# A change to a kernel

A Trainium2 kernel in raw Bass. Each change is traced through the code before it is run; then its result is given, and at the end why.

## The inputs

From the reference program:

~~~python
D_MODEL = 1024
BATCH = 1
SEQ = 1024
DEPTH = 1
DEC_BATCH = 8
DEC_SEQ = 4
PAST_LEN = 8192
PAGE_SIZE = 128
MIX_WIDTH = (3 * D_MODEL) // 2
GROUP_WIDTH = MIX_WIDTH // 3
RET_HEADS = 4
RET_DK = GROUP_WIDTH // RET_HEADS
RET_DV = GROUP_WIDTH // RET_HEADS
RET_CHUNK = 128
LRU_WIDTH = GROUP_WIDTH
LRU_BLOCKS = 8
LRU_BLOCK_W = LRU_WIDTH // LRU_BLOCKS
LRU_C = 8.0
CONV_W = 4
SWA_HEADS = 4
SWA_KV_HEADS = 2
SWA_GROUP = SWA_HEADS // SWA_KV_HEADS
SWA_HEAD_DIM = GROUP_WIDTH // SWA_HEADS
WINDOW = 128
NORM_EPS = 1e-6
NEG_INF = -1e30
SPLIT_SIZES = (RET_HEADS * RET_DK, RET_HEADS * RET_DK, RET_HEADS * RET_DV, RET_HEADS * RET_DV,
               LRU_WIDTH, LRU_WIDTH,
               SWA_HEADS * SWA_HEAD_DIM, SWA_KV_HEADS * SWA_HEAD_DIM, SWA_KV_HEADS * SWA_HEAD_DIM,
               SWA_HEADS * SWA_HEAD_DIM)
IN_WIDTH = sum(SPLIT_SIZES)
SPLIT_IDX = tuple(sum(SPLIT_SIZES[:i + 1]) for i in range(len(SPLIT_SIZES) - 1))
_drawn_inputs = setup_inputs
def setup_inputs(seed: int = 0) -> dict:
    key = jax.random.key(seed)
    ks = jax.random.split(key, 24)
    f32 = jnp.float32
    nrm = lambda k, shape: jax.random.normal(k, shape, dtype=f32)
    u = jax.random.uniform(ks[19], (DEPTH, LRU_WIDTH), dtype=f32, minval=0.9, maxval=0.999)
    p = jnp.power(u, 1.0 / LRU_C)
    lru_lambda = jnp.log(p) - jnp.log1p(-p)
    return {
        'x_prompt': nrm(ks[0], (BATCH, SEQ, D_MODEL)),
        'x_sample': nrm(ks[1], (DEC_BATCH, DEC_SEQ, D_MODEL)),
        'state_ret': 0.5 * nrm(ks[2], (DEPTH, DEC_BATCH, RET_HEADS, RET_DK, RET_DV)),
        'state_lru': 0.5 * nrm(ks[3], (DEPTH, DEC_BATCH, LRU_WIDTH)),
        'state_conv': nrm(ks[4], (DEPTH, DEC_BATCH, CONV_W - 1, LRU_WIDTH)),
        'cache_swa_k': nrm(ks[5], (DEPTH, DEC_BATCH, WINDOW, SWA_KV_HEADS, SWA_HEAD_DIM)),
        'cache_swa_v': nrm(ks[6], (DEPTH, DEC_BATCH, WINDOW, SWA_KV_HEADS, SWA_HEAD_DIM)),
        'norm_g': 1.0 + 0.02 * nrm(ks[7], (DEPTH, D_MODEL)),
        'w_in': nrm(ks[8], (DEPTH, D_MODEL, IN_WIDTH)) * D_MODEL ** -0.5,
        'w_out': nrm(ks[9], (DEPTH, MIX_WIDTH, D_MODEL)) * MIX_WIDTH ** -0.5,
        'ret_norm_g': 1.0 + 0.02 * nrm(ks[10], (DEPTH, RET_HEADS * RET_DV)),
        'conv_w': nrm(ks[11], (DEPTH, CONV_W, LRU_WIDTH)) * CONV_W ** -0.5,
        'conv_b': 0.02 * nrm(ks[12], (DEPTH, LRU_WIDTH)),
        'w_rgate': nrm(ks[13], (DEPTH, LRU_BLOCKS, LRU_BLOCK_W, LRU_BLOCK_W)) * LRU_BLOCK_W ** -0.5,
        'b_rgate': 0.02 * nrm(ks[14], (DEPTH, LRU_WIDTH)),
        'w_igate': nrm(ks[15], (DEPTH, LRU_BLOCKS, LRU_BLOCK_W, LRU_BLOCK_W)) * LRU_BLOCK_W ** -0.5,
        'b_igate': 0.02 * nrm(ks[16], (DEPTH, LRU_WIDTH)),
        'lru_lambda': lru_lambda,
        'q_norm_g': 1.0 + 0.02 * nrm(ks[17], (DEPTH, SWA_HEAD_DIM)),
        'k_norm_g': 1.0 + 0.02 * nrm(ks[18], (DEPTH, SWA_HEAD_DIM)),
        'attn_sinks': nrm(ks[20], (DEPTH, SWA_HEADS)),
    }
def setup_inputs(seed=0):
    import zlib
    import numpy as np
    out = dict(_drawn_inputs(seed))
    spreads = {}
    factors = {'ret_norm_g': 23.288,
     'b_rgate': 8.0,
     'b_igate': 7.087,
     'q_norm_g': 49.637,
     'k_norm_g': 9.03,
     'attn_sinks': 64.0}
    for name, (base, spread) in spreads.items():
        noise = np.random.default_rng([zlib.crc32(name.encode()), seed]).standard_normal(out[name].shape)
        drawn = base * np.exp(spread * noise) if base else spread * noise
        out[name] = __import__('jax').numpy.asarray(drawn.astype(out[name].dtype))
    for name, factor in factors.items():
        out[name] = (out[name] * factor).astype(out[name].dtype)
    return out
~~~

## The kernel

This version passes the check below. Parts that the changes do not touch are left out, as marked.

~~~python
from contextlib import ExitStack
import numpy as np
import concourse.bass as bass
from concourse import mybir
F32 = mybir.dt.float32
F32R = mybir.dt.float32r
ALU = mybir.AluOpType
ACT = mybir.ActivationFunctionType
AX = mybir.AxisListType
P = 128
D = 1024
SEQ = 1024
DB, DS = 8, 4
NS = DB * DS
TOK = SEQ + NS
NT = SEQ // P
KD = D // P
GW = 512
H = 4
DH = GW // H
KM = 3 * GW // P
W_IN = 9 * GW
PIECES = 4
UNIT = 256
NU = W_IN // UNIT
CH = TOK // 3
# ... lines 27 to 30 left out
SCALE = DH ** -0.5
LRU_C = 8.0
AKEYS = WINDOW + NS
UNITS = [("qk", 0), ("qk", 1), ("v", 0), ("v", 1), ("qk", 2), ("qk", 3), ("gB", 0), ("xb", 0),
# ... lines 35 to 41 stand in the diff
FIRST_GROUP = [sum(n_groups(v) for v in range(u)) for u in range(NU + 1)]
GROUPS = [(u, j) for u in range(NU) for j in range(n_groups(u))]
def done(g):
    return sum(UNITS[u][0] not in TOKEN_MAJOR or j < NT for u, j in GROUPS[:g + 1])
def freed(u, j):
# ... lines 47 to 53 left out
    return "act_freed", sum(UNITS[v][0] not in ("kvC", "qC", "gA", "xb") for v, _ in GROUPS[:FIRST_GROUP[u] + j + 1])
K_ORDER = [*range(H, KM), *range(H)]
# ... lines 56 to 65 stand in the diff
    gammas = [float(1.0 - 2.0 ** (-5.0 - h)) for h in range(H)]
    with ExitStack() as ctx:
        def sb(name, shape, dt=F32, scope=ctx):
            return scope.enter_context(nc.sbuf_tensor(name, shape, dt))
# ... lines 70 to 72 left out
        h_hi = big[:, 0:KD * TOK].rearrange("p (k n) -> p k n", k=KD)
        h_lo = big[:, KD * TOK:2 * KD * TOK].rearrange("p (k n) -> p k n", k=KD)
        w_base = 2 * KD * TOK
        wsz = KD * UNIT
        def w_part(slot, part):
            a = w_base + (2 * slot + part) * wsz
            return big[:, a:a + wsz]
        def wo_part(i, part):
            a = w_base + 2 * D * i if i < 2 else (i - 2) * 2 * D if i < KM - 2 else \
                w_base + 2 * wsz + (i - KM + 2) * 2 * D
# ... lines 83 to 89 stand in the diff
        gain = sb("gain", [P, 2, DH])
        st_T = sb("st_T", [P, H, NS])
# ... lines 92 to 101 left out
        xs = [flat[:, c * KD * CH:(c + 1) * KD * CH].rearrange("p (k n) -> p k n", k=KD) for c in range(3)]
        rcol = stat[:, 42:51]
        ecol = stat[:, 51:60]
        qk = [mixed[:, 2 * H + 2 * (h % 2):2 * H + 2 * (h % 2) + 2, :] for h in range(H)]
        with ExitStack() as r:
            sb("mixed_a", [P, 3 * H, TOK], scope=r)
# ... lines 108 to 114 stand in the diff
            o_nrm = sb("o_nrm", [P, 2, P], scope=r)
            S = sb("S", [P, 2, P], scope=r)
# ... lines 117 to 155 left out
        bb = [ctx.enter_context(nc.psum_tensor(f"branch{i}", [P, 512], F32)) for i in range(5)]
        y_banks = [*bb, *(pb[(FIRST_GROUP[NU - 1] + j + 2) % 3] for j in (3, 4, 5))]
        stage = xy[:].rearrange("p a n -> p (a n)")
        wo_raw = [raw[:, 0:D], raw[:, D:2 * D], stage[:, 0:D], stage[:, D:2 * D]]
        names = """par_in ident_in ident_32_in const_in cr_in wg_in cc_in raw_in s0_in kcache_in vcache_in
# ... lines 161 to 169 stand in the diff
            k_ss k_pow kn_set kT_done kT_set q_ss q_pow qn_half qn_set qT_done qT_set
            sc_done biased sink_set mx_set ex_set pr_set pT_done pT_set av_done mix_c
            ssT_done ssT_part ssT_set ss_done smx_set sex_set spr_set spT_done
            spT_part spT_set sav_done smix_half smix_c
            mix_g m_hi_set m_lo_set y_done y_set
            chain_v chain_a chain_p""".split()
        S_ = {n: sem(n) for n in names}
# ... lines 177 to 190 left out
        def chunk_cols(c):
            return slice(c * P, c * P + tile_rows(c))
        n_stores = {}
        def x_part(c, k0, k1):
            return io["x_T"][c][:, k0 * CH:k1 * CH].rearrange("p (k n) -> p k n", k=k1 - k0)
        @block.sync
        def _(sp):
            def store(dst, src, name):
# ... lines 199 to 210 stand in the diff
                    S_["vcache_in"], 16)
            def load_x(g):
                c, f = divmod(g, KD)
                sp.dma_start(x_res[:, g % 3, :], io["x_T"][c][:, f * CH:(f + 1) * CH]).then_inc(
# ... lines 215 to 224 stand in the diff
                        S_[f"x_in{4 * c + q}"], 16)
            load_w(1)
            sp.dma_start(ident[:], io["c_ident"]).then_inc(S_["ident_in"], 16)
            sp.dma_start(ident_32[:], io["c_ident_32"]).then_inc(S_["ident_32_in"], 16)
            sp.dma_start(gain[:].rearrange("p a d -> p (a d)"), io["qk_gain"].partition_broadcast(P)).then_inc(
                S_["const_in"], 16)
            sp.dma_start(st_T[:].rearrange("p f n -> p (f n)"), io["state_T"]).then_inc(S_["const_in"], 16)
            sp.dma_start(cr[:], io["c_ret"]).then_inc(S_["cr_in"], 16)
# ... lines 233 to 237 left out
            for hd in range(H):
                if hd > 0:
                    sp.wait_ge(S_["stored_ret"], 32 * hd)
                else:
                    load_w(2)
                    load_w(3)
                    sp.wait_ge(S_["rb_set"], 5)
                sp.dma_start(s0[:], io["state_ret"][:, hd].rearrange("b d e -> d b e")).then_inc(S_["s0_in"], 16)
                for u in ((4, 5), (6,), (7,), (8,))[hd]:
                    load_w(u)
                if hd == 0:
                    for name, out in (("cache_k", "s_k"), ("cache_v", "s_v")):
# ... lines 250 to 256 stand in the diff
            sp.dma_start(wg[:].rearrange("p h n -> p (h n)"), io["w_gates"]).then_inc(S_["wg_in"], 16)
# ... lines 258 to 260 left out
            sp.dma_start(cc[:], io["c_att"][:, 0:N_CC]).then_inc(S_["cc_in"], 16)
# ... lines 262 to 309 left out
        RET_UNIT = {3: 0, 4: 1, 5: 2, 6: 3}
# ... lines 311 to 319 left out
        def att_slot(u, s):
# ... lines 321 to 325 left out
                return 1, s + 18
# ... lines 327 to 362 stand in the diff
                    pe.matmul(bb[1][:, 0:P], ones[:], ones[:], start=True, stop=True)
                for c in range(3):
                    banks = [proj_bank(2 * c), proj_bank(2 * c + 1)]
                    cols = slice(c * CH, (c + 1) * CH)
# ... lines 367 to 382 stand in the diff
                pe.wait_ge(S_["diag_set"], 1)
                pe.wait_ge(S_["held"], 1)
                for r in range(4):
                    rows = slice(32 * r, 32 * r + 32)
                    pe.matmul(bb[1 + r][:, 0:32 * NT], ones[rows, :], dgs[rows, 0:NT, :].rearrange("p t n -> p (t n)"),
                              start=True, stop=True).then_inc(S_["spread"], 1)
                pe.matmul(bb[0][:, 0:NS], ones[0:32, :], dgs[0:32, NT, :], start=True,
                          stop=True).then_inc(S_["spread"], 1)
            def group_half(u, j, half):
                g = FIRST_GROUP[u] + j
                bank = proj_bank(g)
                if half == 0:
                    if j == 0:
                        pe.wait_ge(S_["w_lo_set"], PIECES * (u + 1))
                        pe.wait_ge(S_["w_hi_set"], PIECES * (u + 1))
# ... lines 398 to 405 stand in the diff
                        n = tile_rows(j)
                        cols = chunk_cols(j)
                        w = [w_part(u % 2, i)[:, k * UNIT:(k + 1) * UNIT] for i in range(2)]
                        mm = three_pass(bank[0:n, 0:UNIT], h_hi[:, k, cols], h_lo[:, k, cols], w[0], w[1],
                                        k == 0, k == KD - 1)
                    else:
                        mt, c = j // 3, j % 3
                        cols = slice(c * CH, (c + 1) * CH)
# ... lines 414 to 416 left out
                if half == 1:
                    mm.then_inc(S_["proj_done"], 1)
            def ret_one(m):
                hd, c = divmod(m, 9)
                n, cols = tile_rows(c), chunk_cols(c)
                if c == 0:
                    pe.wait_ge(S_["act_freed"], freed(UNITS.index(("qk", hd)), 5)[1])
                if m == 0:
                    pe.wait_ge(S_["ident_in"], 16)
                if m > 0:
                    pe.wait_ge(S_["masked"], m)
                    pe.wait_ge(S_["kdec_set"], m)
                pe.matmul(bb[0][0:n, 0:n], qk[hd][:, 1, cols], qk[hd][:, 0, cols], start=True,
                          stop=True).then_inc(S_["scores_done"], 1)
                pe.transpose(bb[0][0:n, P:2 * P], qk[hd][:, 1, cols], ident[:]).then_inc(S_["kturn_done"], 1)
            def ret_two(m):
                hd, c = divmod(m, 9)
                n = tile_rows(c)
                v = v_tok[0:n, hd // 2, c, (hd % 2) * DH:(hd % 2 + 1) * DH]
                if c == 0:
                    pe.wait_ge(S_["act_freed"], freed(UNITS.index(("v", hd // 2)), 8)[1])
                pe.wait_ge(S_["masked"], m + 1)
                pe.wait_ge(S_["qdec_set"], m + 1)
# ... lines 440 to 442 left out
                if c < NT:
                    mm = pe.matmul(o[:, 0:DH], sT[:, m % 2, :], v, start=True, stop=(c == 0))
                    if c > 0:
                        pe.wait_ge(S_["s_set"], m)
# ... lines 447 to 477 stand in the diff
                    pe.wait_ge(S_["o_set"], m + 1)
                    if m > 0:
                        pe.wait_ge(S_["mix_a"], m)
                    if m == 0:
                        pe.wait_ge(S_["held"], 2)
                    pe.transpose(bb[4][:, 0:P], o_nrm[:, m % 2, :], ident[:]).then_inc(S_["oT_done"], 1)
                else:
                    pe.wait_ge(S_["o_ss"], m + 1)
                    pe.wait_ge(S_["mix_a"], m)
# ... lines 487 to 496 stand in the diff
                    pe.wait_ge(S_["wg_in"], 16)
                    pe.wait_ge(S_["mix_a"], 36)
                for c in cs:
                    for part in range(2):
                        q, rows = 2 * c + part, slice(64 * part, 64 * part + 64)
                        if q == 5:
                            pe.wait_ge(S_["gates_read"], 12 * f + 2)
# ... lines 504 to 627 left out
            def side(u, s):
                if u in RET_UNIT and s < 12:
# ... lines 630 to 634 left out
                    if s == 10:
                        ret_two_more(base + NT)
                    if s < 9:
                        ret_one(base + s)
# ... lines 639 to 645 stand in the diff
                    lru_gates(LRU_AT["last"][u, s], (2,))
# ... lines 647 to 692 left out
        def _(act):
            def w_hi(u, piece):
                if u == 0:
                    act.wait_ge(S_[f"w0_in{piece}"], 16)
                else:
                    act.wait_ge(S_["raw_in"], 16 * u)
                if u >= 2:
                    act.wait_ge(S_["proj_done"], done(FIRST_GROUP[u - 1] - 1))
                cols = w_cols(u, piece)
                act.activation(w_part(u % 2, 0)[:, cols], raw[:, cols], ACT.Copy).then_inc(S_["w_hi_set"], 1)
            def x_hi(c, k):
                for p, (k0, _) in enumerate(FIRST_PIECES if c == 0 else ((0, 2), (2, 4), (4, 6), (6, 8))):
# ... lines 705 to 711 stand in the diff
                act.activation(x, x, ACT.Square, accum_out=row_ss[0:tile_rows(t), t:t + 1]).then_inc(S_["sq_set"], 1)
            def spread_copy():
                for r in range(5):
                    act.wait_ge(S_["spread"], r + 1)
# ... lines 716 to 743 left out
            def evacuate(u, j):
# ... lines 745 to 748 left out
                if kind == "v" and j == NT:
                    bank = hold
                    act.wait_ge(S_["held"], TOKEN_UNITS.index(u) + 1)
                mt, c = (j % 2, j // 2) if u == 0 else (j // 3, j % 3)
                cols = slice(c * CH, (c + 1) * CH)
                if kind == "v":
                    n = tile_rows(j)
                    if i == 0 and j == 0:
# ... lines 757 to 762 stand in the diff
                    ins = act.activation(qk[i][:, mt, cols], bank[:, 0:CH], ACT.Copy)
                elif kind in ("gB", "gC"):
# ... lines 765 to 769 left out
                    ins = act.activation(mixed[:, row, cols], bank[:, 0:CH], ACT.Copy)
# ... lines 771 to 954 left out
            def m_high(c, piece):
# ... lines 956 to 961 left out
                if c >= 2:
                    act.wait_ge(S_["y_done"], KD * (c - 1))
                rows = M_ROWS[piece]
# ... lines 965 to 977 stand in the diff
                    x_hi(0, k)
            for k in range(KD):
# ... lines 980 to 1008 left out
        def _(dve):
            count = [0]
            def link(ins):
                count[0] += 1
                ins.then_inc(S_["chain_v"], 1)
                dve.wait_ge(S_["chain_v"], count[0])
            def w_low(u, piece):
                dve.wait_ge(S_["w_hi_set"], PIECES * u + piece + 1)
                cols = w_cols(u, piece)
                dve.tensor_tensor(w_part(u % 2, 1)[:, cols], raw[:, cols], w_part(u % 2, 0)[:, cols].bitcast(F32),
                                  ALU.subtract).then_inc(S_["w_lo_set"], 1)
# ... lines 1020 to 1026 stand in the diff
                link(dve.memset(ecol, 1.0))
                dve.wait_ge(S_["sq_set"], NT + 1)
                dve.tensor_scalar(ecol[:, 0:NT], row_ss[:, 0:NT], 1.0 / D, EPS, ALU.mult, ALU.add).then_inc(
                    S_["e9_set"], 1)
                dve.tensor_scalar(ecol[0:NS, NT:NT + 1], row_ss[0:NS, NT:NT + 1], 1.0 / D, EPS, ALU.mult,
                                  ALU.add).then_inc(S_["e9_set"], 1)
# ... lines 1033 to 1037 left out
                dve.tensor_scalar(ecol, ecol, EPS, None, ALU.mult).then_inc(S_["ecol_set"], 1)
# ... lines 1039 to 1078 left out
            def ret_mask(m):
# ... lines 1080 to 1089 left out
                dve.scalar_tensor_tensor(out=sT[0:n, m % 2, 0:n], in0=bb[0][0:n, 0:n], scalar=rcol[0:n, c:c + 1],
                                         in1=mask, op0=ALU.mult, op1=ALU.mult).then_inc(S_["masked"], 1)
                if m >= 2:
                    dve.wait_ge(S_["kv_done"], m - 1)
                if c < NT:
                    ins = dve.tensor_scalar(k_dec[:, m % 2, :], bb[0][:, P:2 * P],
# ... lines 1096 to 1105 stand in the diff
                dve.wait_ge(S_["kv_done"], m + 1)
                dve.wait_ge(S_["o_done"], m + 1)
                if c == 0:
                    if hd >= 2:
                        dve.wait_ge(S_["stored_ret"], 32 * (hd - 1))
                    ins = dve.tensor_copy(S[:, hd % 2, :], bb[3][:, 0:DH])
                elif c < NT:
# ... lines 1113 to 1125 stand in the diff
                g = par[:, PAR["ret_g"] + hd:PAR["ret_g"] + hd + 1]
                if c < NT:
                    dve.tensor_scalar(mixed[:, hd, chunk_cols(c)], bb[4][:, 0:P], g, None, ALU.mult).then_inc(
                        S_["mix_a"], 1)
                else:
# ... lines 1131 to 1138 stand in the diff
                                             in1=o_rs[:, 1, :], op0=ALU.mult, op1=ALU.mult).then_inc(
                                                 S_["mix_a"], 1)
            def softplus():
                lam = par[:, PAR["lam"]:PAR["lam"] + H]
# ... lines 1143 to 1156 left out
                link(dve.tensor_scalar(half_b[:], par[:, PAR["b_r"]:PAR["b_r"] + 2 * H], 0.5, None, ALU.mult))
# ... lines 1158 to 1314 left out
            def side(u, s):
                if s - 1 in w_at(u) and u + 1 < NU:
                    w_low(u + 1, w_at(u).index(s - 1))
                if u in RET_UNIT and s < 12:
                    base = 9 * RET_UNIT[u]
                    if s < 9:
# ... lines 1321 to 1330 stand in the diff
                    scale_diagonals()
# ... lines 1332 to 1347 left out
                if (u, s) in LRU_AT["scan"]:
# ... lines 1349 to 1355 stand in the diff
                    x_lo(0, k)
            for c in range(1, 3):
                for k in range(KD):
# ... lines 1359 to 1361 left out
            dve.wait_ge(S_["h_lo_set"], 3 * KD)
# ... lines 1363 to 1395 left out
        def _(pool):
            count = [0]
            def link(ins):
                count[0] += 1
                ins.then_inc(S_["chain_p"], 1)
                pool.wait_ge(S_["chain_p"], count[0])
# ... lines 1402 to 1405 left out
            def ret_qdec(m):
                hd, c = divmod(m, 9)
                n = tile_rows(c)
# ... lines 1409 to 1432 stand in the diff
                root(stat[:, 4 + m % 2:5 + m % 2], stat[:, 8 + m % 2:9 + m % 2], P, c).then_inc(S_["o_pow"], 1)
            def sink_column(half, t):
# ... lines 1435 to 1439 left out
                sink = par[:, PAR["sink"] + 2 * half:PAR["sink"] + 2 * half + 2]
# ... lines 1441 to 1467 left out
def constants():
    log_g = np.log1p(-np.power(2.0, -5.0 - np.arange(H)))
    i = np.arange(P)
    d = i[None, :] - i[:, None]
    cr = np.zeros((P, N_CR))
    for h in range(H):
# ... lines 1474 to 1476 left out
        t = np.arange(NS)
        same = (t[:, None] // DS) == (t[None, :] // DS)
        ds = t[None, :] - t[:, None]
        cr[:NS, C_MASKS + h * NS:C_MASKS + (h + 1) * NS] = \
# ... lines 1481 to 1487 stand in the diff
    dist = i[:, None] - k[None, :]
    for h in range(H):
        cc[:, C_BIAS + h * 2 * P:C_BIAS + (h + 1) * 2 * P] = \
            np.where((dist >= 0) & (dist < WINDOW), -slope[h] * dist, NEG)
    rows = [(b, g, s) for b in range(DB) for g in range(2) for s in range(DS)]
    for half in range(2):
# ... lines 1494 to 1502 left out
def laid_out(x):
    f = {k: np.asarray(v) for k, v in x.items()}
    base = {"qk0": 0, "v": 1024, "gA": 1536, "xb": 2048, "gB": 2560, "qC": 3072, "kC": 3584, "vC": 3840, "gC": 4096}
    w = f["w_in"][0]
    units = []
# ... lines 1508 to 1516 left out
    par = np.zeros((P, N_PAR), np.float32)
    def put(name, rows):
        par[:, PAR[name]:PAR[name] + rows.shape[0]] = rows.T
    put("ret_g", f["ret_norm_g"].reshape(H, P))
    put("conv_w", f["conv_w"].reshape(CONV * H, P))
    put("conv_b", f["conv_b"].reshape(H, P))
    b_r, b_i = f["b_rgate"].reshape(H, P), f["b_igate"].reshape(H, P)
# ... lines 1524 to 1530 stand in the diff
            par[r, PAR["sink_s"] + half] = f["attn_sinks"][0, 2 * half + r // DS % 2]
    wg = np.zeros((P, H, P), np.float32)
    r_blocks, i_blocks = f["w_rgate"][0], f["w_igate"][0]
    for h in range(H):
        wg[:64, h] = np.concatenate([r_blocks[2 * h], i_blocks[2 * h]], axis=1)
# ... lines 1536 to 1546 stand in the diff
        "cache_kT": f["cache_swa_k"][0].transpose(2, 3, 0, 1).reshape(2, P, DB * WINDOW), "cache_v": f["cache_swa_v"][0], **constants(),
    }
OUTS = {"y_T": (3, KD, P, CH), "p_ret": (H, DH, DH), "p_lru": (1, GW), "p_conv": (3, GW),
        "p_k": (WINDOW, 2, DH), "p_v": (WINDOW, 2, DH), "s_ret": (DB, H, DH, DH), "s_lru": (DB, GW),
# ... lines 1551 to 1559 left out
    io = {k: nc.dram_tensor(k, v.shape, F32, kind="ExternalInput").ap() for k, v in arrays.items()}
    for name, shape in OUTS.items():
        io[name] = nc.dram_tensor(f"out_{name}", shape, F32, kind="ExternalOutput").ap()
# ... lines 1563 to 1565 left out
    parts = [y[:SEQ], y[SEQ:], *(r[f"out_{name}"] for name in list(OUTS)[1:])]
    return tuple(np.ascontiguousarray(a).reshape(shape) for a, shape in zip(parts, SHAPES))
~~~

## The check

Each version is built for the chip and then run in the instruction-level simulator with its race detector on. The run must end, and the outputs must be finite and agree with the reference within bounds. A version can fail by a data race, a semaphore race, a deadlock, NaN or inf, wrong values, a read of memory that it has not written, or a refusal by the build. The simulator fills memory that was never written with NaN and refuses most reads of bytes that still belong to an earlier tile.

## Change 1, to the kernel above

~~~diff
--- before.py
+++ after.py
@@ -35,7 +35,7 @@
          ("xb", 1), ("gB", 1), ("gC", 0), ("gC", 1), ("kvC", 0), ("qC", 0), ("kvC", 1), ("qC", 1),
          ("gA", 0), ("gA", 1)]
 TOKEN_MAJOR = ("v", "kvC", "qC")
-FIRST_PIECES = ((0, 2), (2, 4), (4, 6), (6, 8))
+FIRST_PIECES = ((0, 1), (1, 3), (3, 5), (5, 8))
 def n_groups(u):
     return NT + 1 if UNITS[u][0] in TOKEN_MAJOR else 6
 TOKEN_UNITS = [u for u in range(NU) if UNITS[u][0] in TOKEN_MAJOR]
@@ -56,10 +56,10 @@
 M_ROWS = (slice(H, KM), slice(0, H))
 def m_count(c, piece):
     return 2 * c + piece + 1
-PAR = {"ret_g": 0, "conv_w": 4, "conv_b": 20, "b_r": 24, "b_i": 28, "lam": 32, "sink": 36, "sink_s": 40, "norm_g": 42}
-N_PAR = 50
-C_MASK, C_QDEC, C_KDEC, C_MASKS, C_QDECS, C_VSEL = 0, 512, 1024, 1028, 1156, 1284
-N_CR = 1316
+PAR = {"ret_g": 0, "conv_w": 4, "conv_b": 20, "b_r": 24, "b_i": 28, "lam": 32, "sink": 36, "sink_s": 40}
+N_PAR = 42
+C_MASK, C_QDEC, C_KDEC, C_MASKS, C_QDECS, C_VSEL, C_FOLD = 0, 512, 1024, 1028, 1156, 1284, 1292
+N_CR = 1324
 C_BIASS, C_BIAS = 0, 2 * AKEYS
 N_CC = C_BIAS + 4 * P
 def layer(nc, io):
@@ -83,7 +83,8 @@
             return big[:, a + part * D:a + (part + 1) * D]
         h_s = sb("h_s", [P, KD, NS])
         hold = sb("hold", [P, UNIT])
-        raw = sb("raw", [P, wsz])
+        lead = sb("lead", [P, KD + wsz])
+        ng, raw = lead[:, 0:KD], lead[:, KD:]
         ident = sb("ident", [P, P])
         ones = sb("ones", [P, P])
         par = sb("par", [P, N_PAR])
@@ -108,7 +109,9 @@
             v_tok = sb("v_tok", [P, 2, NT + 1, UNIT], scope=r)
             cr = sb("cr", [P, N_CR], scope=r)
             s0 = sb("s0", [P, DB, DH], scope=r)
-            v_sel = sb("v_sel", [P, DB, DH], scope=r)
+            v_sel = sb("v_sel", [P, 2, DH], scope=r)
+            q_sel = sb("q_sel", [P, DB * (NS + DS)], scope=r)
+            cross = sb("cross", [P, DH], scope=r)
             sT = sb("sT", [P, 2, P], scope=r)
             k_dec = sb("k_dec", [P, 2, P], scope=r)
             q_dec = sb("q_dec", [P, 2, P], scope=r)
@@ -161,9 +164,9 @@
             w0_in0 w0_in1 w0_in2 w0_in3 x_in0 x_in1 x_in2 x_in3 x_in4 x_in5 x_in6 x_in7 x_in8 x_in9 x_in10 x_in11
             xt_in0 xt_in1 xt_in2 xt_in3 xt_in4 xt_in5 xt_in6 xt_in7 xt_in8 x_again0 x_again1 x_again2 wo_in0 wo_in1 wo_in2 wo_in3
             stored_cache stored_ret stored_tails stored_kv stored_y0 stored_y1 stored_y2
-            ones_set h_hi_set h_lo_set hs_set pre_done held hold_part sq_set e9_set rcol_set ecol_set diag_set spread rb_set
+            ones_set h_hi_set h_lo_set hs_set v_part pre_done held hold_part sq_set e9_set rcol_set ecol_set diag_set spread rb_set
             row_set gate_set ga_set ga_silu w_hi_set w_lo_set proj_done act_freed
-            scores_done kturn_done masked kdec_set qdec_set vsel_set o_done kv_done kv2_done s_set s2_set
+            scores_done kturn_done masked kdec_set qdec_set vsel_set o_done kv_done s_set cross_done cross_set
             o_ss o_pow o_ms o_root o_set oT_done mix_a
             lam_exp decay_set conv_set gates_done gates_read exp_set m2_set m_set
             lru_set xb_set a2_set tails_turned tails_copied
@@ -199,12 +202,11 @@
                 sp.dma_start(dst, src).then_inc(S_[name], 16)
                 n_stores[name] = n_stores.get(name, 0) + 16
             def load_w(u):
-                if u > 0:
-                    sp.wait_ge(S_["w_hi_set"], PIECES * u)
-                    sp.wait_ge(S_["w_lo_set"], PIECES * u)
+                sp.wait_ge(S_["w_hi_set"], PIECES * u)
+                sp.wait_ge(S_["w_lo_set"], PIECES * u)
                 if u - 1 in TOKEN_UNITS:
                     sp.wait_ge(S_["pre_done"], TOKEN_UNITS.index(u - 1) + 1)
-                sp.dma_start(raw[:], io["w_units"][u]).then_inc(S_["raw_in"], 16)
+                sp.dma_start(raw[:], io["w_units"][u - 1]).then_inc(S_["raw_in"], 16)
             def load_cache(half):
                 sp.dma_start(kcT[:].rearrange("p b w -> p (b w)"), io["cache_kT"][half]).then_inc(S_["kcache_in"], 16)
                 sp.dma_start(cache[:], io["cache_v"][:, :, half].rearrange("b w d -> w b d")).then_inc(
@@ -215,10 +217,14 @@
                     S_[f"x_again{g % 3}"], 16)
             for p, (k0, k1) in enumerate(FIRST_PIECES):
                 cols = slice(k0 * UNIT, k1 * UNIT)
-                sp.dma_start(raw[:, cols], io["w_units"][0][:, cols]).then_inc(S_[f"w0_in{p}"], 16)
                 if p == 0:
-                    sp.dma_start(par[:], io["params"]).then_inc(S_["par_in"], 16)
-                sp.dma_start(xs[0][:, k0:k1, :], x_part(0, k0, k1)).then_inc(S_[f"x_in{p}"], 16)
+                    sp.dma_start(lead[:, 0:KD + k1 * UNIT], io["w_first0"]).then_inc(S_["w0_in0"], 16)
+                else:
+                    sp.dma_start(raw[:, cols], io[f"w_first{p}"]).then_inc(S_[f"w0_in{p}"], 16)
+                if p > 1:
+                    sp.dma_start(xs[0][:, k0:k1, :].rearrange("p k n -> p (k n)"), io[f"x_first{p}"]).then_inc(
+                        S_[f"x_in{p}"], 16)
+            sp.dma_start(par[:], io["params"]).then_inc(S_["par_in"], 16)
             for c in range(1, 3):
                 for q in range(4):
                     sp.dma_start(xs[c][:, 2 * q:2 * q + 2, :], x_part(c, 2 * q, 2 * q + 2)).then_inc(
@@ -250,7 +256,7 @@
                         store(io[out][:, 0:WINDOW - DS], io[name][:, DS:WINDOW], "stored_cache")
                 sp.wait_ge(S_["s_set"], 9 * hd + 8)
                 store(io["p_ret"][hd], S[:, hd % 2, :], "stored_ret")
-                sp.wait_ge(S_["s2_set"], hd + 1)
+                sp.wait_ge(S_["s_set"], 9 * hd + 9)
                 store(io["s_ret"][:, hd].rearrange("b d e -> d b e"), s0[:], "stored_ret")
             sp.wait_ge(S_["mix_a"], 36)
             sp.wait_ge(S_["stored_ret"], 32 * H)
@@ -327,36 +333,36 @@
             if u == 17 and s < 6:
                 return 1, s + 30
             return None
-        WARM = 11
+        def state_banks(m):
+            return bb[0][:, UNIT:], bb[3][:, 0:UNIT], bb[4][:, UNIT:], bb[2 - m % 2][:, UNIT:]
+        WARM = 8
         @block.tensor
         def _(pe):
             def three_pass(out, a_hi, a_lo, b_hi, b_lo, first, last):
                 pe.matmul(out, a_lo, b_hi, start=first, stop=False)
                 pe.matmul(out, a_hi, b_lo, start=False, stop=False)
                 return pe.matmul(out, a_hi, b_hi, start=False, stop=last)
-            def sample_rows(u, ks):
+            def sample_rows(u):
                 i = TOKEN_UNITS.index(u)
-                if 0 in ks:
-                    pe.wait_ge(S_["raw_in"], 16 * u)
-                    if i == 0:
-                        pe.wait_ge(S_["hs_set"], 1)
-                    else:
-                        pe.wait_ge(S_["held"], i)
-                    if i == 1:
-                        pe.wait_ge(S_["rb_set"], 5)
-                    if i == 2:
-                        pe.wait_ge(S_["gates_read"], 48)
-                    if i == 3:
-                        pe.wait_ge(S_["tails_copied"], 1)
-                    if i == 5:
-                        pe.wait_ge(S_["smix_c"], 1)
-                for k in ks:
+                pe.wait_ge(S_["raw_in"], 16 * u)
+                if i == 0:
+                    pe.wait_ge(S_["hs_set"], 1)
+                else:
+                    pe.wait_ge(S_["held"], i)
+                if i == 1:
+                    pe.wait_ge(S_["rb_set"], 5)
+                if i == 2:
+                    pe.wait_ge(S_["gates_read"], 48)
+                if i == 3:
+                    pe.wait_ge(S_["tails_copied"], 1)
+                if i == 5:
+                    pe.wait_ge(S_["smix_c"], 1)
+                for k in range(KD):
                     for g in range(4):
                         mm = pe.matmul(bb[4][32 * g:32 * g + NS, 0:64], h_s[:, k, :],
                                        raw[:, k * UNIT + 64 * g:k * UNIT + 64 * g + 64], start=(k == 0),
                                        stop=(k == KD - 1))
-                if KD - 1 in ks:
-                    mm.then_inc(S_["pre_done"], 1)
+                mm.then_inc(S_["pre_done"], 1)
             def first_unit():
                 pe.wait_ge(S_["ones_set"], 1)
                 for _ in range(WARM):
@@ -367,16 +373,23 @@
                     if c == 2:
                         pe.wait_ge(S_["act_freed"], 2)
                     for k in range(KD):
+                        parts = [[w_part(0, i)[:, k * UNIT + mt * P:k * UNIT + (mt + 1) * P] for i in range(2)]
+                                 for mt in range(2)]
                         pe.wait_ge(S_["h_hi_set"], KD * c + k + 1)
-                        pe.wait_ge(S_["h_lo_set"], KD * c + k + 1)
                         for p, (k0, _) in enumerate(FIRST_PIECES):
                             if c == 0 and k == k0:
                                 pe.wait_ge(S_["w_hi_set"], p + 1)
+                        for mt in range(2):
+                            pe.matmul(banks[mt][:, 0:CH], parts[mt][0], h_hi[:, k, cols], start=(k == 0), stop=False)
+                        for p, (k0, _) in enumerate(FIRST_PIECES):
+                            if c == 0 and k == k0:
                                 pe.wait_ge(S_["w_lo_set"], p + 1)
                         for mt in range(2):
-                            w = [w_part(0, i)[:, k * UNIT + mt * P:k * UNIT + (mt + 1) * P] for i in range(2)]
-                            mm = three_pass(banks[mt][:, 0:CH], w[0], w[1], h_hi[:, k, cols], h_lo[:, k, cols],
-                                            k == 0, k == KD - 1)
+                            pe.matmul(banks[mt][:, 0:CH], parts[mt][1], h_hi[:, k, cols], start=False, stop=False)
+                        pe.wait_ge(S_["h_lo_set"], KD * c + k + 1)
+                        for mt in range(2):
+                            mm = pe.matmul(banks[mt][:, 0:CH], parts[mt][0], h_lo[:, k, cols], start=False,
+                                           stop=(k == KD - 1))
                             if k == KD - 1:
                                 mm.then_inc(S_["proj_done"], 1)
             def spread_scale():
@@ -398,8 +411,8 @@
                     name, n = freed(*GROUPS[g - 3])
                     pe.wait_ge(S_[name], n)
                 if UNITS[u][0] in TOKEN_MAJOR and j == NT:
-                    if u + 1 in TOKEN_UNITS:
-                        sample_rows(u + 1, range(4 * half, 4 * half + 4))
+                    if u + 1 in TOKEN_UNITS and half == 1:
+                        sample_rows(u + 1)
                     return
                 for k in range(4 * half, 4 * half + 4):
                     if UNITS[u][0] in TOKEN_MAJOR:
@@ -447,31 +460,34 @@
                         mm = pe.matmul(o[:, 0:DH], q_dec[:, m % 2, :], S[:, hd % 2, :], start=False, stop=True)
                 else:
                     pe.wait_ge(S_["s0_in"], 16 * (hd + 1))
-                    pe.matmul(o[:, 0:NS], v, sT[0:n, m % 2, 0:n], start=True, stop=False, skip_group_check=True)
-                    samp_out(m, range(0, DB // 2))
+                    for e in range(2):
+                        for g in range(4):
+                            b = 2 * g + e
+                            mm = pe.matmul(o[32 * g:32 * g + NS, P:P + DH], q_sel[:, NS * b:NS * b + NS], s0[:, b, :],
+                                           start=(e == 0), stop=(e == 1), skip_group_check=True)
+                    mm.then_inc(S_["cross_done"], 1)
                     return
                 mm.then_inc(S_["o_done"], 1)
                 pe.wait_ge(S_["kdec_set"], m + 1)
                 if m > 0:
                     pe.wait_ge(S_["s_set"], m)
-                if c == 0 and hd > 0:
-                    pe.wait_ge(S_["s2_set"], hd)
                 pe.matmul(bb[3][:, 0:DH], k_dec[:, m % 2, :], v, start=True, stop=True).then_inc(S_["kv_done"], 1)
-            def samp_out(m, bs):
-                o, hd = bb[1 + m % 2], m // 9
-                for b in bs:
-                    cols = slice(b * DS, (b + 1) * DS)
-                    mm = pe.matmul(o[:, cols], s0[:, b, :], q_dec[:, m % 2, cols], start=False,
-                                   stop=(b == DB - 1), skip_group_check=True)
-                return mm
             def ret_two_more(m):
-                hd = m // 9
-                samp_out(m, range(DB // 2, DB)).then_inc(S_["o_done"], 1)
+                hd, o = m // 9, bb[1 + m % 2]
+                pe.wait_ge(S_["masked"], m + 1)
+                pe.matmul(o[:, 0:NS], v_tok[0:NS, hd // 2, NT, (hd % 2) * DH:(hd % 2 + 1) * DH], sT[0:NS, m % 2, 0:NS],
+                          start=True, stop=False, skip_group_check=True)
+                pe.wait_ge(S_["cross_set"], hd + 1)
+                pe.matmul(o[:, 0:NS], cross[:], cr[:, C_FOLD:C_FOLD + NS], start=False, stop=True,
+                          skip_group_check=True).then_inc(S_["o_done"], 1)
                 pe.wait_ge(S_["kdec_set"], m + 1)
                 pe.wait_ge(S_["s_set"], m)
-                pe.wait_ge(S_["vsel_set"], DB * (hd + 1))
-                pe.matmul(bb[3][:, :], k_dec[:, m % 2, :], v_sel[:, 0:4, :].rearrange("p b d -> p (b d)"),
-                          start=True, stop=True).then_inc(S_["kv_done"], 1)
+                pe.wait_ge(S_["vsel_set"], 2 * (hd + 1))
+                for g, out in enumerate(state_banks(m)):
+                    rows = slice(32 * g, 32 * g + NS)
+                    mm = pe.matmul(out, k_dec[rows, m % 2, :], v_sel[rows, :, :].rearrange("p b d -> p (b d)"),
+                                   start=True, stop=True, skip_group_check=True)
+                mm.then_inc(S_["kv_done"], 1)
             def ret_three(m):
                 hd, c = divmod(m, 9)
                 if c < NT:
@@ -487,10 +503,6 @@
                     pe.wait_ge(S_["ones_set"], 1)
                     pe.matmul(bb[4][:, 0:NS], ones[:], o_sq[:, 0:NS], start=True, stop=True).then_inc(
                         S_["oT_done"], 1)
-                    pe.wait_ge(S_["s_set"], m + 1)
-                    pe.matmul(bb[3][:, :], k_dec[:, m % 2, :],
-                              v_sel[:, 4:8, :].rearrange("p b d -> p (b d)"), start=True,
-                              stop=True).then_inc(S_["kv2_done"], 1)
             def lru_gates(f, cs):
                 pe.wait_ge(S_["conv_set"], f + 1)
                 if f == 0 and cs[0] == 0:
@@ -639,7 +651,7 @@
                 if (u, s) == (2, 3):
                     spread_scale()
                 if (u, s) in ((1, 11), (11, 11)):
-                    sample_rows(u + 1, range(KD))
+                    sample_rows(u + 1)
                 if (u, s) in LRU_AT["gates"]:
                     lru_gates(LRU_AT["gates"][u, s], (0, 1))
                 if (u, s) in LRU_AT["last"]:
@@ -705,7 +717,7 @@
                     if k == k0:
                         act.wait_ge(S_[f"x_in{4 * c + p}"], 16)
                 act.activation(h_hi[:, k, c * CH:(c + 1) * CH], xs[c][:, k, :], ACT.Copy,
-                               scale=par[:, PAR["norm_g"] + k:PAR["norm_g"] + k + 1]).then_inc(S_["h_hi_set"], 1)
+                               scale=ng[:, k:k + 1]).then_inc(S_["h_hi_set"], 1)
             def x_square(t):
                 act.wait_ge(S_[f"xt_in{t}"], 16)
                 x = x_tok[t][0:tile_rows(t), :]
@@ -757,6 +769,11 @@
                         act.wait_ge(S_["rcol_set"], 3)
                     ins = act.activation(v_tok[0:n, i, j, :], bank[0:n, 0:UNIT], ACT.Copy,
                                          scale=rcol[0:n, j:j + 1])
+                    if j == NT:
+                        ins.then_inc(S_["v_part"], 1)
+                        act.wait_ge(S_["v_part"], i + 1)
+                        for g in range(1, 4):
+                            ins = act.activation(v_tok[g * NS:(g + 1) * NS, i, j, :], v_tok[0:n, i, j, :], ACT.Copy)
                 elif kind == "qk":
                     if j == 0 and i >= 2:
                         act.wait_ge(S_["mix_a"], 9 * (i - 1))
@@ -965,13 +982,16 @@
                 act.activation(m_hi[:, c % 2, rows, :], mixed[:, rows, c * CH:(c + 1) * CH], ACT.Copy).then_inc(
                     S_["m_hi_set"], 1)
             def lam_exp():
+                act.wait_ge(S_["par_in"], 16)
                 act.activation(sp_t[:, 0, :], par[:, PAR["lam"]:PAR["lam"] + H], ACT.Abs).then_inc(
                     S_["chain_a"], 1)
                 act.wait_ge(S_["chain_a"], 1)
                 act.activation(sp_t[:, 1, :], sp_t[:, 0, :], ACT.Exp, scale=-1.0).then_inc(S_["lam_exp"], 1)
+            for p in range(2):
+                act.dma_start(xs[0][:, FIRST_PIECES[p][0]:FIRST_PIECES[p][1], :].rearrange("p k n -> p (k n)"),
+                              io[f"x_first{p}"]).then_inc(S_[f"x_in{p}"], 16)
             act.wait_ge(S_["ones_set"], 1)
             act.activation(junk[:, 0:1], ones[:, 0:1], ACT.Copy)
-            act.wait_ge(S_["par_in"], 16)
             for p, (k0, k1) in enumerate(FIRST_PIECES):
                 w_hi(0, p)
                 for k in range(k0, k1):
@@ -1020,7 +1040,7 @@
             def x_lo(c, k):
                 dve.wait_ge(S_["h_hi_set"], KD * c + k + 1)
                 dve.scalar_tensor_tensor(out=h_lo[:, k, c * CH:(c + 1) * CH], in0=xs[c][:, k, :],
-                                         scalar=par[:, PAR["norm_g"] + k:PAR["norm_g"] + k + 1],
+                                         scalar=ng[:, k:k + 1],
                                          in1=h_hi[:, k, c * CH:(c + 1) * CH].bitcast(F32), op0=ALU.mult,
                                          op1=ALU.subtract).then_inc(S_["h_lo_set"], 1)
             def token_scale():
@@ -1096,10 +1116,9 @@
                                             cr[:, C_KDEC + hd:C_KDEC + hd + 1], rcol[:, c:c + 1], ALU.mult,
                                             ALU.mult)
                 else:
-                    dve.memset(k_dec[NS:2 * NS, m % 2, :], 0.0)
-                    dve.memset(k_dec[2 * NS:P, m % 2, :], 0.0)
-                    ins = dve.tensor_scalar(k_dec[0:n, m % 2, :], bb[0][0:n, P:2 * P], rcol[0:n, c:c + 1], None,
-                                            ALU.mult)
+                    for g in range(4):
+                        ins = dve.tensor_scalar(k_dec[g * NS:(g + 1) * NS, m % 2, :], bb[0][0:n, P:2 * P],
+                                                rcol[0:n, c:c + 1], None, ALU.mult)
                 ins.then_inc(S_["kdec_set"], 1)
             def ret_state(m):
                 hd, c = divmod(m, 9)
@@ -1113,13 +1132,18 @@
                     ins = dve.scalar_tensor_tensor(out=S[:, hd % 2, :], in0=S[:, hd % 2, :],
                                                    scalar=float(gammas[hd] ** P), in1=bb[3][:, 0:DH],
                                                    op0=ALU.mult, op1=ALU.add)
-                else:
-                    ins = samp_state(hd, 0)
                 ins.then_inc(S_["s_set"], 1)
-            def samp_state(hd, q):
-                part = s0[:, 4 * q:4 * q + 4, :].rearrange("p b e -> p (b e)")
-                return dve.scalar_tensor_tensor(out=part, in0=part, scalar=float(gammas[hd] ** DS),
-                                                in1=bb[3][:, :], op0=ALU.mult, op1=ALU.add)
+            def samp_state(m, gs):
+                dve.wait_ge(S_["kv_done"], m + 1)
+                dve.wait_ge(S_["o_done"], m + 1)
+                for g in gs:
+                    part = s0[:, 2 * g:2 * g + 2, :].rearrange("p b e -> p (b e)")
+                    ins = dve.scalar_tensor_tensor(out=part, in0=part, scalar=float(gammas[m // 9] ** DS),
+                                                   in1=state_banks(m)[g], op0=ALU.mult, op1=ALU.add)
+                return ins
+            def ret_cross(m):
+                dve.wait_ge(S_["cross_done"], m // 9 + 1)
+                dve.tensor_copy(cross[:], bb[1 + m % 2][:, P:P + DH]).then_inc(S_["cross_set"], 1)
             def ret_mix(m):
                 hd, c = divmod(m, 9)
                 dve.wait_ge(S_["oT_done"], m + 1)
@@ -1131,8 +1155,6 @@
                     link(dve.scalar_tensor_tensor(out=o_rs[:, 0, :], in0=bb[4][:, 0:NS], scalar=1.0 / DH,
                                                   in1=erow[:], op0=ALU.mult, op1=ALU.add))
                     dve.reciprocal(o_rs[:, 0, :], o_rs[:, 0, :]).then_inc(S_["o_ms"], 1)
-                    dve.wait_ge(S_["kv2_done"], hd + 1)
-                    samp_state(hd, 1).then_inc(S_["s2_set"], 1)
                     dve.wait_ge(S_["o_set"], m + 1)
                     dve.wait_ge(S_["o_root"], hd + 1)
                     dve.scalar_tensor_tensor(out=mixed[:, hd, SEQ:TOK], in0=o_nrm[:, m % 2, 0:NS], scalar=g,
@@ -1321,10 +1343,14 @@
                         ret_mask(base + s)
                     if 1 <= s < 9:
                         ret_state(base + s - 1)
+                    if s == 9:
+                        ret_cross(base + NT)
                     if s == 10:
-                        ret_state(base + NT)
+                        samp_state(base + NT, (2,))
                     if s >= 3:
                         ret_mix(base + s - 3)
+                    if s == 10:
+                        samp_state(base + NT, (0, 1, 3)).then_inc(S_["s_set"], 1)
                 if (u, s) == (1, 10):
                     token_scale()
                 if (u, s) == (2, 1):
@@ -1349,7 +1375,6 @@
                     lru_scan(LRU_AT["scan"][u, s])
                 if att_slot(u, s):
                     att_side(*att_slot(u, s))
-            dve.wait_ge(S_["par_in"], 16)
             for p, (k0, k1) in enumerate(FIRST_PIECES):
                 w_low(0, p)
                 for k in range(k0, k1):
@@ -1409,24 +1434,28 @@
                 if m == 0:
                     pool.wait_ge(S_["cr_in"], 16)
                     pool.wait_ge(S_["rb_set"], 5)
-                    link(pool.memset(v_sel[NS:2 * NS], 0.0))
-                    link(pool.memset(v_sel[2 * NS:P], 0.0))
+                    link(pool.memset(q_sel[:], 0.0))
                 if c == 0:
                     pool.wait_ge(S_["act_freed"], freed(UNITS.index(("qk", hd)), 5)[1])
                 if m >= 2:
                     pool.wait_ge(S_["o_done"], m - 1)
                 dec = cr[:, C_QDEC + hd * P:C_QDEC + (hd + 1) * P] if c < NT else \
                     cr[:, C_QDECS + hd * NS:C_QDECS + (hd + 1) * NS]
-                pool.tensor_tensor(q_dec[:, m % 2, 0:n], qk[hd][:, 0, chunk_cols(c)], dec, ALU.mult).then_inc(
-                    S_["qdec_set"], 1)
-                if c < DB:
+                q = qk[hd][:, 0, chunk_cols(c)]
+                if c < NT:
+                    pool.tensor_tensor(q_dec[:, m % 2, :], q, dec, ALU.mult).then_inc(S_["qdec_set"], 1)
+                else:
+                    pool.tensor_tensor(q_sel[:].rearrange("p (b n) -> p b n", b=DB)[:, :, 0:DS],
+                                       q.rearrange("p (b i) -> p b i", b=DB), dec.rearrange("p (b i) -> p b i", b=DB),
+                                       ALU.mult).then_inc(S_["qdec_set"], 1)
+                if c < 2:
                     if c == 0:
                         pool.wait_ge(S_["act_freed"], freed(UNITS.index(("v", hd // 2)), 8)[1])
                         if hd > 0:
-                            pool.wait_ge(S_["kv2_done"], hd)
-                    col = C_VSEL + hd * DB + c
-                    pool.tensor_scalar(v_sel[0:NS, c, :], v_tok[0:NS, hd // 2, NT, (hd % 2) * DH:(hd % 2 + 1) * DH],
-                                       cr[0:NS, col:col + 1], None, ALU.mult).then_inc(S_["vsel_set"], 1)
+                            pool.wait_ge(S_["kv_done"], 9 * hd)
+                    col = C_VSEL + 2 * hd + c
+                    pool.tensor_scalar(v_sel[:, c, :], v_tok[:, hd // 2, NT, (hd % 2) * DH:(hd % 2 + 1) * DH],
+                                       cr[:, col:col + 1], None, ALU.mult).then_inc(S_["vsel_set"], 1)
             def ret_root(m):
                 hd, c = divmod(m, 9)
                 pool.wait_ge(S_["o_ss"], m + 1)
@@ -1481,7 +1510,10 @@
             np.where(same & (ds >= 0), np.exp(np.maximum(ds, 0) * log_g[h]), 0) * SCALE
         cr[:, C_QDECS + h * NS:C_QDECS + (h + 1) * NS] = np.exp((t % DS + 1) * log_g[h])[None, :]
         for b in range(DB):
-            cr[:NS, C_VSEL + h * DB + b] = (t // DS == b) * np.exp((DS - 1 - t % DS) * log_g[h]) * SCALE
+            g = b // 2
+            cr[g * NS:(g + 1) * NS, C_VSEL + 2 * h + b % 2] = \
+                (t // DS == b) * np.exp((DS - 1 - t % DS) * log_g[h]) * SCALE
+    cr[:, C_FOLD:C_FOLD + NS] = np.tile(np.eye(NS), (4, 1))
     slope = 2.0 ** (-8.0 * np.arange(1, H + 1) / H)
     cc = np.zeros((P, N_CC + 4 * P))
     k = np.arange(2 * P) - P
@@ -1524,7 +1556,6 @@
     put("b_r", np.concatenate([b_r[:, :64], b_i[:, :64]], axis=1))
     put("b_i", np.concatenate([b_i[:, 64:], b_r[:, 64:]], axis=1))
     put("lam", f["lru_lambda"].reshape(H, P))
-    put("norm_g", f["norm_g"].reshape(KD, P))
     par[:, PAR["sink"]:PAR["sink"] + H] = f["attn_sinks"]
     for half in range(2):
         for r in range(2 * NS):
@@ -1536,11 +1567,18 @@
         wg[64:, h] = np.concatenate([i_blocks[2 * h + 1], r_blocks[2 * h + 1]], axis=1)
     x = np.concatenate([f["x_prompt"].reshape(SEQ, D), f["x_sample"].reshape(NS, D)])
     state = np.concatenate([f["state_conv"].reshape(DB * 3, GW), f["state_lru"].reshape(DB, GW)])
+    x_T = x.reshape(3, CH, KD, P).transpose(0, 3, 2, 1).reshape(3, P, KD * CH)
+    first = {}
+    for p, (k0, k1) in enumerate(FIRST_PIECES):
+        piece = units[0][:, k0 * UNIT:k1 * UNIT]
+        first[f"w_first{p}"] = np.concatenate([f["norm_g"].reshape(KD, P).T, piece], axis=1) if p == 0 else piece
+        first[f"x_first{p}"] = x_T[0][:, k0 * CH:k1 * CH]
     return {
+        **first,
         "x_prompt": f["x_prompt"].reshape(SEQ, D), "x_sample": f["x_sample"].reshape(NS, D),
-        "x_T": x.reshape(3, CH, KD, P).transpose(0, 3, 2, 1).reshape(3, P, KD * CH),
+        "x_T": x_T,
         "state_T": state.reshape(NS, H, P).transpose(2, 1, 0).reshape(P, H * NS),
-        "w_units": np.stack(units), "w_out": f["w_out"][0], "params": par,
+        "w_units": np.stack(units[1:]), "w_out": f["w_out"][0], "params": par,
         "qk_gain": np.concatenate([f["q_norm_g"][0], f["k_norm_g"][0]]),
         "w_gates": wg.reshape(P, H * P), "state_ret": f["state_ret"][0],
         "cache_k": f["cache_swa_k"][0],
~~~

### Trace

**Step 1. Inventory, in diff order.**
- FIRST_PIECES becomes 1, 2, 2, 3 k-tiles.
- PAR loses norm_g. C_FOLD=1292, N_CR=1324.
- `lead` holds `ng` (8 columns) plus `raw`.
- v_sel shrinks to 2 blocks; q_sel [P,288] and cross [P,128] are new.
- Semaphores v_part, cross_done and cross_set are added; kv2_done and s2_set go.
- SP: `w_units[u - 1]`, w_first/x_first pieces, params later; s_ret waits on s_set.
- PE: state_banks, WARM=8, unsplit sample_rows, reordered first_unit, new sample-state path.
- ACT: `ng` scale, v rows replicated, two x DMAs, par_in wait moved into lam_exp.
- DVE: k_dec replicated, samp_state by group, ret_cross.
- Pool: q_sel, masked v_sel. Host: matching arrays.

**Step 2. First pieces.** `lead[:, 0:KD + k1 * UNIT]` is 264 columns, matching norm_g (8) plus piece 0 (256). The later pieces have 512, 512 and 768 columns: 256+512+512+768=2048=wsz. x pieces 0 and 1 come from ACT and 2 and 3 from SP, each with its own x_in semaphore. `ng` shares the DMA counted by w0_in0. ACT waits for it in `w_hi(0, 0)` before any x_hi; DVE's first x_lo follows w_hi_set from that instruction. Units 1 and up: load_w(1) reads index 0 and raises raw_in to 16, as `16 * u` expects. w_cols is left out.

**Step 3. The par_in waits.** ACT now waits in lam_exp. Does DVE read par unordered? Softplus consumes what lam_exp produces, but its wait and the placements of both calls are left out. ret_mix reads par only from unit 3 on. No printed line shows a read ahead of the load. Pool's waits before its use of `sink` are also left out.

**Step 4. first_unit.** Per k the order is hi·hi for both mt, lo·hi for both, then hi·lo. `start=(k == 0)` sits on the first product, and stop on the last product of k=7. The two mt use different banks, so neither start clears the other's bits. Each operand's wait precedes its use.

**Step 5. q_sel arithmetic.** The write view has pitch 36, so batch b lands at 36b..36b+3 = 32b+4b onward. The read block is 32b..32b+31. For b=0 the columns are 0..3; b=3 gives 12..15 of its block; b=7 gives 252..255, which is 28..31 of its block. The rest is zero from the linked memset. Cross output at partitions 32g sums e=0,1, batches 2g and 2g+1. C_FOLD stacks four identity matrices, so `cross` folds to [DH, 32], the same sum as before. Pool rewrites q_sel one head later, after `o_done >= m - 1`, which covers the earlier readers.

**Step 6. State update.** v_sel column 2h+e on rows 32g is nonzero only for t//4 = 2g+e, and the columns end at 1292. k_dec and v_tok are replicated on four 32-row groups. `k_dec[rows]` by `v_sel[rows]` gives batches 2g, 2g+1 in 256 columns, what `s0[:, 2 * g:2 * g + 2, :]` expects. v_part orders ACT's first write before its copies; the final copy carries the freed increment, and ScalarE is strict FIFO in the Trainium skill's engine-queue account. All new partition starts are multiples of 32.

**Step 7. Row tiles.** Four K=32 matmuls use different row groups. Do they share a bank? For m=8: bb[0], bb[3], bb[4], bb[2]; o is bb[1]. For m=17: the fourth is bb[1], o is bb[2]. All are distinct, as the Trainium skill's PSUM page demands of different row tiles.

**Step 8. Cross copy against the first o matmul.** ret_two_more writes `o[:, 0:NS]` before waiting on cross_set, while DVE may read o's columns P:P+DH in the same bank. ret_mix(base+s-3) implies that PE's ret_three(base+7) belongs to s=10. It waits mix_a >= base+7, met by ret_mix(base+6) at DVE s=9, after ret_cross in that slot. The call stands in the left-out lines 630 to 634, directly above `if s == 10:`, and those five lines fit base, ret_three and ret_two. With that placement the copy is ordered, but the print does not confirm it.

**Step 9. Other banks on entry.** bb[3]: `s_set, m` covers the previous reader. bb[0]: kdec_set m+1 covers DVE's last read. The m-1 output bank: the same ret_three waits o_set m, after that output was consumed. bb[4]: DVE runs `samp_state(base + NT, (2,))`, which waits kv_done, before ret_mix(base+7) reads the transpose. ret_three(base+8) then needs mix_a base+8, after group 2 was read.

**Step 10. Banks on exit.** The next head's ret_two waits masked m+1, a DVE increment after the whole samp_state, before touching the fourth bank; bb[3] writes wait s_set. For bb[0], ret_one of the next head waits only masked and kdec_set equal to m, both raised before samp_state reads `bb[0][:, UNIT:]`. The columns differ but the bank is shared. Does anything else order it? PE's next unit starts with `w_lo_set, PIECES * (u + 1)`; DVE raises it in slots after w_at(u), and a last conversion at s=11 would follow samp_state. w_at is left out, so this stays open and is the main doubt.

**Step 11. Counts.** s_set rises 8+1=9 per head, and SP waits 9hd+9 before storing s0. kv_done rises once per chunk, 9 per head; Pool waits 9·hd before rewriting v_sel. vsel_set is 2 per head and cross_set 1. DVE's kv_done and o_done waits in samp_state are met by PE's ret_two_more, whose cross_set was raised at DVE s=9: no cycle. The fold's read of cross ends before the next head's ret_cross because samp_state waited o_done.

**Step 12. Space and sample_rows.** v_sel drops 3072 bytes per partition; q_sel adds 1152, cross 512 and cr 32: a decrease. Unsplitting sample_rows keeps its waits, and its pre_done increment stays single.

**Step 13. Weighing.** Arithmetic, counts and lifetimes close. The riskiest new access is DVE's read of bb[0]'s upper half beside the next ret_one; `pe.wait_ge(S_["w_lo_set"], PIECES * (u + 1))` closes it if the last conversion comes late in the unit. A pass is forecast, with a data race on a PSUM bank as the alternative.

Verdict before the run: it passes the check (chance of passing: 69 in 100).

### Result

The version failed with a data race.

~~~text
PsumBankConflict: PSUM bank conflict (core 0): PE WRITE(branch0) and the earlier DVE READ(branch0) both use PSUM bank 3, partitions 0-31, and nothing orders them: the earlier instruction is DVE instruction #169 and engine PE is only synchronized with DVE instructions through #168.
Prior Instruction I-7386 : DVE TensorScalarPtr wait:S[o_done]>=18 out=[dt.float32@s0_set:[[1024, 128], [1, 256]]] in=[dt.float32@s0_set:[[1024, 128], [1, 256]], 0.9389496445655823, dt.float32@branch0_set+256:[[512, 128], [1, 256]]] op0=AluOpType.mult reverse0=False op1=AluOpType.add reverse1=False apply_transpose=False is_tensor_scalar_addr=False is_scalar_tensor_tensor=True is_tensor_tensor_scan=False negate_second_output=False 
Current Instruction I-1669 :  PE Matmult wait:S[kdec_set]>=18 out=[dt.float32@branch0_set:[[512, 128], [1, 128]]] in=[dt.float32@mixed_set+8448:[[12672, 128], [1, 128]], dt.float32@mixed_set+9504:[[12672, 128], [1, 128]]] start_tensor_calc=True stop_tensor_calc=True tile_size=(128, 128) tile_position=(0, 0)  update:S[scores_done]++1
~~~

## Trying a fix

Step 10 found this: `ret_one(18)` writes `branch0` after waiting for `masked` and `kdec_set` 18. DVE #169, head 1's `samp_state(17, (0, 1, 3))`, still reads columns from 256 in that bank. `s_set` 18 follows that read; PE must wait for it at `c == 0`.

~~~diff
--- before.py
+++ after.py
@@ -440,4 +440,6 @@
                     pe.wait_ge(S_["masked"], m)
                     pe.wait_ge(S_["kdec_set"], m)
+                    if c == 0:
+                        pe.wait_ge(S_["s_set"], m)
                 pe.matmul(bb[0][0:n, 0:n], qk[hd][:, 1, cols], qk[hd][:, 0, cols], start=True,
                           stop=True).then_inc(S_["scores_done"], 1)
~~~

`s_set` reaches 9, 18 and 27 only with the last `samp_state` instruction of each head, which DVE issues after its read of `bb[0]`, so each new head's first score matmul follows it. The count is unchanged. DVE needs only PE work of the preceding head for that increment, so a cycle is unlikely. The other state banks already have waits after their reads; a fault in later heads or units that this one hid is the remaining risk. Chance of passing: 85 in 100.

The patched version passed the check.

The run confirms the cause; the patched version was not run on a chip. The patch cures the fault. It also keeps a head's first scores from overlapping groups 1 and 3, whose banks they do not touch; a semaphore on group 0 alone would order less. The forecast's "needs only PE work of the preceding head" is false: before that slot, `w_low` waits for `w_hi_set`, and `w_hi` for `proj_done` of projections. That no cycle arises rests on the run, since `w_at` and lines 630 to 634 are left out.

## Why change 1 failed

The rule is on the Trainium skill's PSUM page: two engines may not touch one bank and quadrant unordered, even in disjoint columns.

Before the change the sample state was updated from `bb[3]`, guarded by `s_set` and `s2_set`; the last DVE reader of `bb[0]` before a later head's first scores was `ret_mask`, covered by `kdec_set`. On a chip the same page gives `PSUM_COLLISION` and wrong data if the two accesses overlap; whether they do is not run.

The trace in hindsight. Step 10 reached the exact spot and rightly left it open. Its "waits only" omits the `act_freed` wait at `c == 0`; the message shows that this wait does not order the read either. Step 13 then declared "Arithmetic, counts and lifetimes close" and let `pe.wait_ge(S_["w_lo_set"], PIECES * (u + 1))` close the access "if the last conversion comes late". That condition was never established; an open question was counted as a pass.

The printed code did not settle it, since `w_at` is left out. In DVE's `side`, `w_low` stands at the top of a slot and the closing `samp_state` further down in s=10, so a conversion at s=10 or earlier does not order that read. `ret_two` already waited on `s_set` for `bb[3]`; `ret_one` had no such wait for `bb[0]` until the patched version. Step 11's count of `s_set`, on which that wait rests, holds.

To carry over. When a change gives a PSUM bank a new, later reader, check that the next writer on another engine is ordered after that reader, directly or through a chain of waits, wherever both touch the same bank and quadrant, whatever the columns. A semaphore raised for another purpose closes the question only where its increment is shown to come after the read.
